# A change to a kernel

A Trainium2 kernel in Tile. Each change is traced through the code before it is run; then its result is given, and at the end why.

## The inputs

From the reference program:

~~~python
D_MODEL = 1024
BATCH = 1
SEQ = 1024
DEPTH = 1
DILATED_PATTERNS = ((128, 1), (512, 4), (2048, 16))
N_GROUPS = len(DILATED_PATTERNS)
HEADS_PER_GROUP = 4
N_HEADS_A = N_GROUPS * HEADS_PER_GROUP
HEAD_DIM = 128
QKV_WIDTH = N_HEADS_A * HEAD_DIM
ATTN_OUT = HEADS_PER_GROUP * HEAD_DIM
CONV_DIM = D_MODEL
CONV_WIDTH = 31
D_FF = 2816
FFN_CONV_WIDTH = 3
N_BUCKETS = 32
MAX_DISTANCE = 2048
IN_WIDTH = 3 * QKV_WIDTH + 2 * CONV_DIM + 2 * D_MODEL
RMS_EPS = 1e-6
LN_EPS = 1e-5
NEG_INF = -1e30
kernel_name = "hybrid_dilated_attn_conformer_convffn"
_drawn_inputs = setup_inputs
def setup_inputs(seed: int = 0) -> dict:
    key = jax.random.key(seed)
    ks = jax.random.split(key, 24)
    f32 = jnp.float32
    nrm = lambda k, shape, scale: jax.random.normal(k, shape, f32) * scale
    gain = lambda k, shape: 1.0 + 0.05 * jax.random.normal(k, shape, f32)
    return {
        "x": jax.random.normal(ks[0], (BATCH, SEQ, D_MODEL), f32),
        "w_in": nrm(ks[1], (DEPTH, D_MODEL, IN_WIDTH), D_MODEL ** -0.5),
        "b_gate": nrm(ks[2], (DEPTH, 2 * D_MODEL), 0.02),
        "rel_bias": nrm(ks[3], (N_BUCKETS, N_HEADS_A), 0.5),
        "w_attn_out": nrm(ks[4], (DEPTH, ATTN_OUT, D_MODEL), ATTN_OUT ** -0.5),
        "conv_dw_w": nrm(ks[5], (DEPTH, CONV_WIDTH, CONV_DIM), CONV_WIDTH ** -0.5),
        "conv_dw_b": nrm(ks[6], (DEPTH, CONV_DIM), 0.02),
        "conv_ln_g": gain(ks[7], (DEPTH, CONV_DIM)),
        "conv_ln_b": nrm(ks[8], (DEPTH, CONV_DIM), 0.02),
        "conv_pw_w": nrm(ks[9], (DEPTH, CONV_DIM, D_MODEL), CONV_DIM ** -0.5),
        "w_out": nrm(ks[10], (DEPTH, D_MODEL, D_MODEL), D_MODEL ** -0.5),
        "norm_mix_pre": gain(ks[11], (DEPTH, D_MODEL)),
        "norm_mix_post": gain(ks[12], (DEPTH, D_MODEL)),
        "norm_ffn_pre": gain(ks[13], (DEPTH, D_MODEL)),
        "norm_ffn_post": gain(ks[14], (DEPTH, D_MODEL)),
        "w_up": nrm(ks[15], (DEPTH, D_MODEL, 2 * D_FF), D_MODEL ** -0.5),
        "ffn_conv_w": nrm(ks[16], (DEPTH, FFN_CONV_WIDTH, 2 * D_FF), FFN_CONV_WIDTH ** -0.5),
        "ffn_conv_b": nrm(ks[17], (DEPTH, 2 * D_FF), 0.02),
        "w_down": nrm(ks[18], (DEPTH, D_FF, D_MODEL), D_FF ** -0.5),
    }
def setup_inputs(seed=0):
    import zlib
    import numpy as np
    out = dict(_drawn_inputs(seed))
    spreads = {}
    factors = {'b_gate': 8.0, 'conv_ln_b': 3.492, 'ffn_conv_b': 3.476}
    for name, (base, spread) in spreads.items():
        noise = np.random.default_rng([zlib.crc32(name.encode()), seed]).standard_normal(out[name].shape)
        drawn = base * np.exp(spread * noise) if base else spread * noise
        out[name] = __import__('jax').numpy.asarray(drawn.astype(out[name].dtype))
    for name, factor in factors.items():
        out[name] = (out[name] * factor).astype(out[name].dtype)
    return out
~~~

## The kernel

This version passes the check below. Parts that the changes do not touch are left out, as marked.

~~~python
import math
from contextlib import ExitStack
import numpy as np
import concourse.bass as bass
import concourse.tile as tile
from concourse import mybir
from concourse.masks import make_identity
from concourse._compat import with_exitstack
F32 = mybir.dt.float32
F32R = mybir.dt.float32r
I32 = mybir.dt.int32
AF = mybir.ActivationFunctionType
ALU = mybir.AluOpType
AX = mybir.AxisListType
P = 128
S = 1024
D = 1024
KC = D // P
NT = S // P
NH = 4
HD = 128
DFF = 2816
NF = DFF // P
TAPS = 31
RMS_EPS = 1e-6
LN_EPS = 1e-5
MASK = 1e30
LAG = 2000
QSCALE = HD ** -0.5
DILATION = (1, 4, 16)
BW = (384, 384, 256)
BOFF = (0, 384, 768)
BCOLS = 1024
def t5_bucket(dist):
    dist = np.asarray(dist)
    d = np.maximum(dist, 1).astype(np.float32)
    large = 16 + (np.log(d / np.float32(16)) / np.float32(math.log(2048 / 16)) * np.float32(16)).astype(np.int32)
    return np.where(dist < 16, dist, np.minimum(large, 31))
def bias_selector():
    sel = np.zeros((33, BCOLS), np.float32)
    sel[32] = MASK
    for g, r in enumerate(DILATION):
        for x in range(BW[g]):
            if g < 2:
                rel = 255 - x
                ok = 0 <= rel <= 128
            else:
                delta = 127 - x
                rel = delta // 2
                ok = delta >= 0 and delta % 2 == 0
            if ok:
                sel[32, BOFF[g] + x] = 0.0
                sel[int(t5_bucket(rel * r)), BOFF[g] + x] = -1.0
    return sel
def score_tiles(g):
    out = []
    for n in range(NT):
        first = n == 0 if g == 0 else n % 2 == 0 if g == 1 else True
        if first:
            out.append((n * P, P, P if g < 2 else 0))
        else:
            out.append(((n - 1) * P, 2 * P, 0))
    return out
@with_exitstack
def trunk_kernel(ctx: ExitStack, tc: tile.TileContext, a, out):
    nc = tc.nc
    PSUM = bass.MemoryType.PSUM
    const = ctx.enter_context(tc.tile_pool(name="const", bufs=1))
    wpool = ctx.enter_context(tc.tile_pool(name="wpool", bufs=1))
    dpool = ctx.enter_context(tc.tile_pool(name="dpool", bufs=31))
    psum = ctx.enter_context(tc.tile_pool(name="psum", bufs=1, space=PSUM))
    dram = ctx.enter_context(tc.tile_pool(name="dram", bufs=1, space=bass.MemoryType.DRAM))
    def pp_tile():
        return psum.tile([P, S], F32, tag="pp", name="pp", bufs=2)
    banks = [0]
    def ps_tile(shape=(P, 512), tag=None):
        if tag is None:
            tag = ("ps", "pt", "ps", "po")[banks[0] % 4]
            banks[0] += 1
        return psum.tile(list(shape), F32, tag=tag, name=tag, bufs=2 if tag == "ps" else 1)
    n_tiles = [0]
    def dt(dtype=F32, shape=(P, S)):
        n_tiles[0] += 1
        return dpool.tile(list(shape), dtype, tag="d", name=f"d{n_tiles[0]}", uniquify=True)
    def f(ap):
        return ap.bitcast(F32)
    ident = const.tile([P, P], F32, name="ident")
    make_identity(nc, ident)
    mix_g = const.tile([P, KC], F32, name="mix_g")
    ffn_g = const.tile([P, KC], F32, name="ffn_g")
    conv_w = const.tile([P, KC, TAPS], F32, name="conv_w")
    conv_b = const.tile([P, KC], F32, name="conv_b")
    gate_b = const.tile([P, 2 * KC], F32, name="gate_b")
    ffn_w = const.tile([P, 2 * NF, 3], F32, name="ffn_w")
    ffn_b = const.tile([P, 2 * NF], F32, name="ffn_b")
    def small_loads():
        nc.scalar.dma_start(ffn_g, a["ffn_g"])
        nc.scalar.dma_start(conv_w, a["conv_w"])
        nc.scalar.dma_start(conv_b, a["conv_b"])
        nc.scalar.dma_start(gate_b, a["gate_b"])
        nc.scalar.dma_start(ffn_w, a["ffn_w"])
        nc.scalar.dma_start(ffn_b, a["ffn_b"])
    def rsqrt_of(ss, scale, eps, pool, tag, n=1):
        h = pool.tile([P, n], F32, tag=f"{tag}h", name=f"{tag}h", bufs=2)
        y = pool.tile([P, n], F32, tag=f"{tag}y", name=f"{tag}y", bufs=2)
        t = pool.tile([P, n], F32, tag=f"{tag}t", name=f"{tag}t", bufs=2)
        nc.vector.tensor_scalar(h, ss, scale, eps, op0=ALU.mult, op1=ALU.add)
        nc.vector.tensor_scalar(t.bitcast(I32), h.bitcast(I32), 1, None, op0=ALU.logical_shift_right)
        nc.vector.tensor_scalar(y.bitcast(I32), t.bitcast(I32), -1.0, float(0x5F3759DF - (1 << 31)),
                                op0=ALU.mult, op1=ALU.add)
        nc.vector.tensor_scalar(h, h, 0.5, None, op0=ALU.mult)
        for _ in range(3):
            if n == 1:
                nc.vector.scalar_tensor_tensor(t, y, h, y, op0=ALU.mult, op1=ALU.mult)
            else:
                nc.vector.tensor_mul(t, y, y)
                nc.vector.tensor_mul(t, t, h)
            nc.vector.scalar_tensor_tensor(y, t, 1.5, y, op0=ALU.subtract, op1=ALU.mult)
        return y
    def transposed(rows, parts, gain, tag=None):
        n = len(rows)
        for k in range(KC):
            pt = ps_tile((P, n, P), tag)
            for t in range(n):
                nc.tensor.transpose(pt[:, t, :], rows[t][:, k * P:(k + 1) * P], ident)
            pt = pt.rearrange("p a b -> p (a b)")
            hi, lo = parts(k)
            nc.scalar.activation(hi, pt, AF.Copy, scale=gain[:, k:k + 1])
            nc.vector.scalar_tensor_tensor(lo, pt, gain[:, k:k + 1], f(hi), op0=ALU.mult, op1=ALU.subtract)
    def split(raw, shape, pool, tag, bufs):
        hi = pool.tile(list(shape), F32R, tag=f"{tag}h", name=f"{tag}h", bufs=bufs)
        lo = pool.tile(list(shape), F32R, tag=f"{tag}l", name=f"{tag}l", bufs=bufs)
        nc.scalar.copy(hi, raw)
        nc.vector.tensor_sub(lo, raw, f(hi))
        return hi, lo
    def load_pair(src, groups):
        res = []
        for g in range(groups):
            raw = wpool.tile([P, 2, 256], F32, tag="wr", name="wr", bufs=3)
            nc.sync.dma_start(raw, src[g])
            res.append(split(raw, (P, 2, 256), wpool, "w", 7))
        return res
    def load_v(g, k):
        raw = wpool.tile([P, NH * HD], F32, tag="wr", name="wr", bufs=3)
        nc.sync.dma_start(raw, a["w_v"][g, k])
        return split(raw, (P, NH * HD), wpool, "w", 7)
    def mm3(ps, lh, ll, rh, rl, first, last):
        nc.tensor.matmul(ps, lh, rh, start=first, stop=False)
        nc.tensor.matmul(ps, lh, rl, start=False, stop=False)
        nc.tensor.matmul(ps, ll, rh, start=False, stop=last)
    def project(w, c, x, ps, halves=(0, 1)):
        nk = 2 * len(w)
        cs = slice(c * P, c * P + P)
        for h in halves:
            for k in range(nk):
                wh, wl = w[k // 2]
                xh, xl = x(k, h)
                mm3(ps[:, h * 512:h * 512 + 512], wh[:, k % 2, cs], wl[:, k % 2, cs], xh, xl, k == 0, k == nk - 1)
    with ExitStack() as mix:
        hTh, hTl = [], []
        def full(xh, xl):
            return lambda k, h: (xh[k][:, h * 512:h * 512 + 512], xl[k][:, h * 512:h * 512 + 512])
        h_in = full(hTh, hTl)
        with tc.tile_pool(name="xs", bufs=1) as xs:
            xt = [dt() for _ in range(NT)]
            for i in range(NT):
                nc.sync.dma_start(xt[i], a["x"][i * P:(i + 1) * P, :])
            nc.scalar.dma_start(mix_g, a["mix_g"])
            hTh += [dt(F32R) for _ in range(KC)]
            hTl += [dt(F32R) for _ in range(KC)]
            first_w = None
            for T0, n in ((0, 1), (1, 3), (4, 4)):
                rows = xt[T0:T0 + n]
                ss = xs.tile([P, 4], F32, tag="ss", name="ss", bufs=2)
                for t in range(n):
                    sq = xs.tile([P, D], F32, tag="sq", name="sq", bufs=2)
                    nc.scalar.activation(sq, rows[t], AF.Square, accum_out=ss[:, t:t + 1])
                r = rsqrt_of(ss[:, :n], 1.0 / D, RMS_EPS, xs, f"rx{n}", n)
                for t in range(n):
                    if n == 4 and t == 3:
                        nc.scalar.mul(rows[t], rows[t], r[:, t:t + 1])
                    else:
                        nc.vector.tensor_scalar(rows[t], rows[t], r[:, t:t + 1], None, op0=ALU.mult)
                ts = slice(T0 * P, (T0 + n) * P)
                transposed(rows, lambda k: (hTh[k][:, ts], hTl[k][:, ts]), mix_g)
                if not first_w:
                    first_w = [load_v(0, k) for k in range(4)]
            small_loads()
        convn = dram.tile([S, D], F32, name="convn")
        oscr = dram.tile([S, 3, NH, HD], F32, name="oscr")
        mscr = dram.tile([S, 3, NH, 2], F32, name="mscr")
        sigc = dram.tile([KC, P, S], F32, name="sigc")
        vscr = dram.tile([12, BCOLS], F32, name="vscr")
        bscr = dram.tile([12, P, BW[0]], F32, name="bscr")
        with tc.tile_pool(name="att", bufs=1) as att:
            relb = att.tile([33, 12], F32, name="relb")
            sel = att.tile([33, BCOLS], F32, tag="cin", name="sel", bufs=2)
            vrow = att.tile([12, BCOLS], F32, tag="cin", name="vrow", bufs=2)
# ... lines 199 to 201 left out
            for h in range(2):
                pv = ps_tile()
                nc.tensor.matmul(pv[:12, :], relb, sel[:, h * 512:(h + 1) * 512], start=True, stop=True)
                nc.vector.tensor_copy(vrow[:, h * 512:(h + 1) * 512], pv[:12, :])
            nc.scalar.dma_start(vscr, vrow)
# ... lines 207 to 211 left out
            def conv(m, cin):
                acc = att.tile([P, S], F32, tag="acc", name="acc", bufs=2)
                with tc.high_priority(offset=-LAG):
                    nc.vector.tensor_scalar(acc, cin[:, 0:S], conv_w[:, m, 0:1], conv_b[:, m:m + 1],
                                            op0=ALU.mult, op1=ALU.add)
                    for k in range(1, TAPS):
                        nc.vector.scalar_tensor_tensor(acc, cin[:, k:k + S], conv_w[:, m, k:k + 1], acc,
                                                       op0=ALU.mult, op1=ALU.add)
                ready.append((m, cin, acc))
            def conv_out():
                m, nat, acc = ready.pop(0)
                for q in range(2):
                    pt = ps_tile((P, 4, P), "pt")
                    for k in range(4):
                        nc.tensor.transpose(pt[:, k, :], acc[:, (4 * q + k) * P:(4 * q + k + 1) * P], ident)
                    nc.scalar.copy(nat[:, q * 512:(q + 1) * 512], pt.rearrange("p a b -> p (a b)"))
                nc.gpsimd.dma_start(
                    convn.rearrange("(n p) (m c) -> p n m c", p=P, c=P)[:, :, m, :],
                    nat[:, 0:S].rearrange("p (n c) -> p n c", c=P))
            def glu(m):
                w = load_pair(a["w_glu"][m], 4)
                pv, pg = pp_tile(), pp_tile()
                cin = att.tile([P, TAPS - 1 + S], F32, tag="cin", name="cin", bufs=2)
                project(w, 1, h_in, pg)
                nc.scalar.activation(cin[:, TAPS - 1:], pg, AF.Sigmoid)
                project(w, 0, h_in, pv)
                nc.vector.memset(cin[:, 0:TAPS - 1], 0.0)
                nc.vector.tensor_mul(cin[:, TAPS - 1:], pv, cin[:, TAPS - 1:])
                conv(m, cin)
            def perm(ap, g):
                if g == 0:
                    return ap
                r = 4 if g == 1 else 8
                return ap.rearrange("p (i r) -> p r i", r=r)
            def blocks(ap, g):
                if g == 0:
                    return ap
                r = 4 if g == 1 else 8
                return ap.rearrange("p (r i) -> p r i", r=r)
            def values_of(g):
                vt = [dt(F32R, (P, NH, 2, HD)) for _ in range(NT)]
                st = 1 if g == 0 else 4 if g == 1 else 8
                for half in range(2):
                    pv = [pp_tile() for _ in range(2)]
                    for k in range(KC):
                        wh, wl = first_w[k] if (g, half) == (0, 0) and k < 4 else load_v(g, k)
                        for t4 in range(4):
                            T = half * 4 + t4
# ... lines 260 to 271 left out
            def head(g, j, vt, n_out):
                bt = att.tile([P, 256], F32, tag="bias", name="bias", bufs=2)
# ... lines 274 to 291 left out
            def core(g, j, bt, qk, vt):
                tiles = score_tiles(g)
                steps = list(range(0, NT, 2))
                ost = att.tile([P, NT, HD], F32, tag="ost", name="ost", bufs=2)
                ml = att.tile([P, NT, 2], F32, tag="ml", name="ml", bufs=2)
                def scores(T2):
                    qh, ql, kh, kl = qk
                    ps = ps_tile((P, 2, 256), "ps")
                    for t in range(2):
                        k0, nk, b0 = tiles[T2 + t]
                        qs = slice((T2 + t) * P, (T2 + t + 1) * P)
                        ks = slice(k0, k0 + nk)
                        mm3(ps[:, t, :nk], qh[:, qs], ql[:, qs], kh[:, ks], kl[:, ks], True, True)
                    return ps
                def softmax(T2, ps):
                    sn = att.tile([P, 2, 256], F32, tag="sn", name="sn", bufs=2)
                    pe = att.tile([P, 2, 256], F32, tag="pe", name="pe", bufs=2)
                    for t in range(2):
                        k0, nk, b0 = tiles[T2 + t]
                        nc.vector.tensor_tensor_reduce(
                            out=sn[:, t, :nk], in0=ps[:, t, :nk], in1=bt[:, b0:b0 + nk], scale=1.0,
                            scalar=3e38, op0=ALU.add, op1=ALU.min, accum_out=ml[:, T2 + t, 0:1])
                        nc.scalar.activation(pe[:, t, :nk], sn[:, t, :nk], AF.Exp, bias=ml[:, T2 + t, 0:1],
                                             scale=-1.0, accum_out=ml[:, T2 + t, 1:2])
                    return pe
                def values(T2, pe):
                    idx = [(t, b) for t in range(2) for b in range(tiles[T2 + t][1] // P)]
                    n = len(idx)
                    pt = ps_tile((P, 4, P), "pt")
                    for i, (t, b) in enumerate(idx):
                        nc.tensor.transpose(pt[:, i, :], pe[:, t, b * P:(b + 1) * P], ident)
                    th = att.tile([P, 4, P], F32R, tag="th", name="th", bufs=2)
                    tl = att.tile([P, 4, P], F32R, tag="tl", name="tl", bufs=2)
                    nc.scalar.copy(th[:, :n, :], pt[:, :n, :])
                    nc.vector.tensor_sub(tl[:, :n, :], pt[:, :n, :], f(th[:, :n, :]))
                    po = ps_tile((P, 2, 2 * HD), "po")
# ... lines 328 to 339 left out
                def spill():
                    for scr, src in ((oscr, ost), (mscr, ml)):
                        if g == 0:
                            dst = scr.rearrange("(n q) g j e -> q n g j e", q=P)[:, :, g, j, :]
                            nc.gpsimd.dma_start(dst, src)
                        elif g == 1:
                            dst = scr.rearrange("(n q r) g j e -> q r n g j e", n=2, r=4)
                            for r in range(4):
                                nc.gpsimd.dma_start(dst[:, r, :, g, j, :], src[:, 2 * r:2 * r + 2, :])
                        else:
                            dst = scr.rearrange("(q b) g j e -> q b g j e", b=8)[:, :, g, j, :]
                            nc.gpsimd.dma_start(dst, src)
# ... lines 352 to 366 left out
            def gates(mp, which, sink):
                w = load_pair(a["w_gate"][which * 4 + mp], 4)
                for c in range(2):
                    m = 2 * mp + c
                    pg = pp_tile()
                    project(w, c, h_in, pg)
                    sg = dt()
                    nc.scalar.activation(sg, pg, AF.Sigmoid, bias=gate_b[:, which * KC + m:which * KC + m + 1])
                    sink(m, sg)
# ... lines 376 to 379 left out
        with tc.tile_pool(name="mid", bufs=1) as mid:
            ln_g = mid.tile([P, KC], F32, name="ln_g")
            ln_b = mid.tile([P, KC], F32, name="ln_b")
            nc.scalar.dma_start(ln_g, a["ln_g"])
            nc.scalar.dma_start(ln_b, a["ln_b"])
            def nat_tile():
                return mid.tile([P, S], F32, tag="nat", name="nat", bufs=5)
            mls = mid.tile([P, NT, 3, NH, 2], F32, name="mls")
            beta = mid.tile([P, NT, 3, NH], F32, name="beta")
            wsum = mid.tile([P, NT, NH], F32, name="wsum")
# ... lines 390 to 405 left out
            def merge(n):
# ... lines 407 to 409 left out
                ld = mid.tile([P, 3, NH, HD], F32, tag="ld", name="ld", bufs=2)
                nc.sync.dma_start(ld, oscr[n * P:(n + 1) * P])
                for g in range(3):
                    nc.vector.tensor_mul(ld[:, g], ld[:, g], beta[:, n, g].unsqueeze(2).to_broadcast((P, NH, HD)))
                nc.vector.tensor_add(ld[:, 0], ld[:, 0], ld[:, 1])
                nc.vector.tensor_add(ld[:, 0], ld[:, 0], ld[:, 2])
                pt = ps_tile((P, 4, P))
                for j in range(NH):
                    nc.tensor.transpose(pt[:, j, :], ld[:, 0, j, :], ident)
                cs = slice(n * P, (n + 1) * P)
                for j in range(NH):
                    nc.scalar.copy(aTh[j][:, cs], pt[:, j, :])
                    nc.vector.tensor_sub(aTl[j][:, cs], pt[:, j, :], f(aTh[j][:, cs]))
            weights()
            ga = {}
# ... lines 425 to 429 left out
            def norm_half(h):
                nat = []
                for t in range(4 * h, 4 * h + 4):
                    x = nat_tile()
                    nc.sync.dma_start(x, convn[t * P:(t + 1) * P, :])
                    st = mid.tile([P, 2, 6], F32, tag="st", name="st", bufs=2)
                    mv = mid.tile([P, 2], F32, tag="mv", name="mv", bufs=2)
# ... lines 437 to 440 left out
                    nc.vector.tensor_scalar(x, x, mv[:, 0:1], r, op0=ALU.subtract, op1=ALU.mult)
                    nat.append(x)
                for k in range(KC):
                    pt = ps_tile((P, 4, P))
                    for t in range(4):
                        nc.tensor.transpose(pt[:, t, :], nat[t][:, k * P:(k + 1) * P], ident)
                    s = mid.tile([P, 512], F32, tag="s", name="s", bufs=2)
                    nc.scalar.activation(s, pt.rearrange("p a b -> p (a b)"), AF.Silu,
                                         scale=ln_g[:, k:k + 1], bias=ln_b[:, k:k + 1])
                    cT[k, h] = dt(F32R, (P, 2, 512))
                    nc.scalar.copy(cT[k, h][:, 0], s)
                    nc.vector.tensor_sub(cT[k, h][:, 1], s, f(cT[k, h][:, 0]))
            def y_a(mp):
                w = load_pair(a["w_attn_out"][mp], 2)
                for c in range(2):
                    py = pp_tile()
                    project(w, c, full(aTh, aTl), py)
                    nc.vector.tensor_mul(ga[2 * mp + c], py, ga[2 * mp + c])
            y_a(0)
# ... lines 460 to 465 left out
            for mp in range(4):
                w = load_pair(a["conv_pw"][mp], 4)
                for c in range(2):
                    m = 2 * mp + c
                    gc = nat_tile()
                    nc.sync.dma_start(gc, sigc[m])
                    py = pp_tile()
                    project(w, c, lambda k, h: (cT[k, h][:, 0], cT[k, h][:, 1]), py)
                    for h in range(2):
                        mT[m, h] = dt(F32R, (P, 2, 512))
                        ts = slice(h * 512, h * 512 + 512)
                        nc.vector.tensor_mul(gc[:, ts], py[:, ts], gc[:, ts])
                        nc.vector.tensor_add(gc[:, ts], gc[:, ts], ga[m][:, ts])
                        nc.scalar.copy(mT[m, h][:, 0], gc[:, ts])
                        nc.vector.tensor_sub(mT[m, h][:, 1], gc[:, ts], f(mT[m, h][:, 0]))
        x2s = dram.tile([S, D], F32, name="x2s")
        h2T = {}
        with tc.tile_pool(name="res", bufs=1) as res:
            post = res.tile([P, D], F32, name="post")
            nc.scalar.dma_start(post, a["norm_mix_post"].to_broadcast((P, D)))
            wo = {}
            for q in range(2):
                for k in range(KC):
                    raw = wpool.tile([P, 512], F32, tag="wr", name="wr", bufs=3)
                    nc.sync.dma_start(raw, a["w_out"][k * P:(k + 1) * P, q * 512:(q + 1) * 512])
                    if q == 0 and k < 7:
                        wo[k, q] = split(raw, (P, 512), wpool, "w", 7)
                    else:
                        t = dt(F32R, (P, 2, 512))
                        nc.scalar.copy(t[:, 0], raw)
                        nc.vector.tensor_sub(t[:, 1], raw, f(t[:, 0]))
                        wo[k, q] = (t[:, 0], t[:, 1])
            def nat2(tag, bufs):
                return res.tile([P, D], F32, tag=tag, name=tag, bufs=bufs)
            for h in range(2):
                h2 = []
                for t in range(4):
                    T = 4 * h + t
                    xr = nat2("xr", 2)
                    nc.sync.dma_start(xr, a["x"][T * P:(T + 1) * P, :])
                    po = pp_tile()
                    ts = slice(t * P, (t + 1) * P)
                    for q in range(2):
                        for k in range(KC):
                            mm3(po[:, q * 512:(q + 1) * 512], mT[k, h][:, 0, ts], mT[k, h][:, 1, ts], *wo[k, q],
                                k == 0, k == KC - 1)
                    y = nat2("y", 5)
                    ss = res.tile([P, 4], F32, tag="ss", name="ss", bufs=2)
                    cols = [slice(q * 512, q * 512 + 512) for q in range(2)]
                    if T < NT - 1:
                        oc = nat2("oc", 1)
                        for cs in cols:
                            nc.scalar.copy(oc[:, cs], po[:, cs])
                        po = oc
                    for q, cs in enumerate(cols):
                        nc.scalar.activation(y[:, cs], po[:, cs], AF.Square, accum_out=ss[:, q:q + 1])
                    nc.vector.tensor_add(ss[:, 0:1], ss[:, 0:1], ss[:, 1:2])
                    r = rsqrt_of(ss[:, 0:1], 1.0 / D, RMS_EPS, res, "ro")
                    for q, cs in enumerate(cols):
                        nc.vector.scalar_tensor_tensor(y[:, cs], po[:, cs], r, post[:, cs], op0=ALU.mult, op1=ALU.mult)
                        nc.vector.tensor_add(xr[:, cs], y[:, cs], xr[:, cs])
                        nc.scalar.activation(y[:, cs], xr[:, cs], AF.Square, accum_out=ss[:, 2 + q:3 + q])
                    nc.gpsimd.dma_start(x2s[T * P:(T + 1) * P, :], xr)
                    nc.vector.tensor_add(ss[:, 2:3], ss[:, 2:3], ss[:, 3:4])
                    r2 = rsqrt_of(ss[:, 2:3], 1.0 / D, RMS_EPS, res, "rp")
                    nc.vector.tensor_scalar(y, xr, r2, None, op0=ALU.mult)
                    h2.append(y)
                for k in range(KC):
                    h2T[k, h] = dt(F32R, (P, 2, 512))
                transposed(h2, lambda k: (h2T[k, h][:, 0], h2T[k, h][:, 1]), ffn_g)
    with tc.tile_pool(name="ffn", bufs=1) as ffn:
        def h2_in(k, h):
            return h2T[k, h][:, 0], h2T[k, h][:, 1]
        acc = []
        fT = {}
        G = 2
        def conv3(ps, c, o, lo, hi):
            nc.scalar.activation(o[:, lo:hi], ps[:, lo:hi], AF.Identity, scale=ffn_w[:, c, 2:3], bias=ffn_b[:, c:c + 1])
            for k in (1, 0):
                d = 2 - k
                b = max(lo, d)
                nc.vector.scalar_tensor_tensor(o[:, b:hi], ps[:, b - d:hi - d], ffn_w[:, c, k:k + 1], o[:, b:hi],
                                               op0=ALU.mult, op1=ALU.add)
        def up(j, cuts=1):
            w = load_pair(a["w_up"][j], 4)
            pu = [pp_tile() for _ in range(2)]
            u = [ffn.tile([P, S], F32, tag="u", name="u", bufs=4) for _ in range(2)]
            fT[j] = fh, fl = dt(F32R), dt(F32R)
            n = S // cuts
            for lo in range(0, S, n):
                ts = slice(lo, lo + n)
                for c in range(2):
                    project(w, c, h2_in, pu[c], range(2 // cuts) if lo == 0 else (1,))
                    src = pu[c]
                    if j == 0:
                        src = ffn.tile([P, S], F32, tag="u", name="u", bufs=4)
                        (nc.vector.tensor_copy if c else nc.scalar.copy)(src, pu[c])
                    conv3(src, c * NF + j, u[c], lo, lo + n)
                nc.scalar.activation(u[0][:, ts], u[0][:, ts], AF.Gelu_apprx_tanh)
                nc.vector.tensor_mul(u[0][:, ts], u[0][:, ts], u[1][:, ts])
                nc.scalar.copy(fh[:, ts], u[0][:, ts])
                nc.vector.tensor_sub(fl[:, ts], u[0][:, ts], f(fh[:, ts]))
        post = ffn.tile([P, D], F32, name="post")
        nc.scalar.dma_start(post, a["norm_ffn_post"].to_broadcast((P, D)))
        def finish(T):
            o = acc[T]
            xr = ffn.tile([P, D], F32, tag="u", name="u", bufs=4)
            nc.sync.dma_start(xr, x2s[T * P:(T + 1) * P, :])
            ss = ffn.tile([P, 2], F32, tag="ss", name="ss", bufs=2)
            sq = pp_tile()
            cols = [slice(q * 512, q * 512 + 512) for q in range(2)]
            for q, cs in enumerate(cols):
                nc.scalar.activation(sq[:, cs], o[:, cs], AF.Square, accum_out=ss[:, q:q + 1])
                nc.vector.tensor_mul(o[:, cs], o[:, cs], post[:, cs])
            nc.vector.tensor_add(ss[:, 0:1], ss[:, 0:1], ss[:, 1:2])
            r = rsqrt_of(ss[:, 0:1], 1.0 / D, RMS_EPS, ffn, "rf")
            for cs in cols:
                nc.vector.scalar_tensor_tensor(o[:, cs], o[:, cs], r, xr[:, cs], op0=ALU.mult, op1=ALU.add)
                nc.sync.dma_start(out[T * P:(T + 1) * P, cs], o[:, cs])
        def down(ks, first=False, last=False):
            wd = {}
            for q in range(2):
                for n, k in enumerate(ks):
                    raw = wpool.tile([P, 512], F32, tag="wr", name="wr", bufs=3)
                    nc.sync.dma_start(raw, a["w_down"][k * P:(k + 1) * P, q * 512:(q + 1) * 512])
                    wd[k, q] = split(raw, (P, 512), *((ffn, "wd", 4) if n < G else (wpool, "w", 7)))
            for T in range(NT):
                ts = slice(T * P, (T + 1) * P)
                if first:
                    acc.append(dt() if T else ffn.tile([P, D], F32, name="acc0"))
                for q in range(2):
                    po = ps_tile()
                    for k in ks:
                        mm3(po, fT[k][0][:, ts], fT[k][1][:, ts], *wd[k, q], k == ks[0], k == ks[-1])
                    o = acc[T][:, q * 512:(q + 1) * 512]
                    if first:
                        nc.vector.tensor_copy(o, po)
                    else:
                        nc.vector.tensor_add(o, o, po)
                if last:
                    finish(T)
        groups = [list(range(k, k + G)) for k in range(0, NF, G)]
        for n, ks in enumerate(groups):
            for k in ks:
                up(k, 2 if k == NF - 1 else 1)
            if 0 < n < len(groups) - 1:
                down(groups[n - 1], first=n == 1)
        down(groups[-2] + groups[-1], last=True)
def _pairs(w, cols):
    K, N = w.shape
    blk = w.reshape(K // 256, 2, P, N // P, P)
    out = []
    for c0, c1 in cols:
        out.append(np.stack([blk[:, :, :, c0], blk[:, :, :, c1]], axis=3).transpose(0, 2, 1, 3, 4))
    return np.ascontiguousarray(np.stack(out).reshape(len(cols), K // 256, P, 2, 256))
_OUT = ((1, S, D), "float32")
def _layout(i):
    w_in = i["w_in"][0]
    b = {"v": 24, "c_val": 36, "c_gate": 44, "g_a": 52, "g_c": 60}
    def vec(v):
        return np.ascontiguousarray(v.reshape(-1, P).T)
    two = [(2 * m, 2 * m + 1) for m in range(4)]
    return {
        "x": i["x"][0],
        "mix_g": vec(i["norm_mix_pre"][0]), "norm_mix_post": i["norm_mix_post"],
        "ffn_g": vec(i["norm_ffn_pre"][0]), "norm_ffn_post": i["norm_ffn_post"],
        "rel_bias": i["rel_bias"], "sel": bias_selector(),
        "w_glu": _pairs(w_in, [(b["c_val"] + m, b["c_gate"] + m) for m in range(KC)]),
        "w_qk": _pairs(w_in, [(h, 12 + h) for h in range(12)]),
        "w_v": np.ascontiguousarray(w_in[:, b["v"] * P:(b["v"] + 12) * P].reshape(KC, P, 3, 512).transpose(2, 0, 1, 3)),
        "w_gate": _pairs(w_in, [(b["g_a"] + m, b["g_a"] + m + 1) for m in range(0, 16, 2)]),
        "w_attn_out": _pairs(i["w_attn_out"][0], two),
        "conv_pw": _pairs(i["conv_pw_w"][0], two),
        "w_out": i["w_out"][0],
        "w_up": _pairs(i["w_up"][0], [(j, NF + j) for j in range(NF)]),
        "w_down": i["w_down"][0],
        "gate_b": vec(i["b_gate"][0]),
        "conv_w": np.ascontiguousarray(i["conv_dw_w"][0].reshape(TAPS, KC, P).transpose(2, 1, 0)),
        "conv_b": vec(i["conv_dw_b"][0]), "ln_g": vec(i["conv_ln_g"][0]), "ln_b": vec(i["conv_ln_b"][0]),
        "ffn_w": np.ascontiguousarray(i["ffn_conv_w"][0].reshape(3, 2 * NF, P).transpose(2, 1, 0)),
        "ffn_b": vec(i["ffn_conv_b"][0]),
    }
def kernel(**inputs):
    import concourse.bacc as bacc
    from concourse.bass_utils import run_bass_kernel_spmd
    nc = bacc.Bacc("TRN2", target_bir_lowering=False, num_devices=1)
    arrays, a = {}, {}
    for name, v in _layout({k: np.asarray(v) for k, v in inputs.items()}).items():
        v = np.ascontiguousarray(v)
        arrays[f"in_{name}_dram"] = v
        a[name] = nc.dram_tensor(f"in_{name}_dram", v.shape, mybir.dt.from_np(v.dtype), kind="ExternalInput").ap()
    out = nc.dram_tensor("out_0_dram", _OUT[0], mybir.dt.from_np(np.dtype(_OUT[1])), kind="ExternalOutput").ap()
    with tile.TileContext(nc, schedule_with_timeline_sim=True) as tc:
        trunk_kernel(tc, a, out[0])
    r = run_bass_kernel_spmd(nc, [arrays], core_ids=[0])
    return r.results[0]["out_0_dram"]
~~~

## The check

Each version is built for the chip and then run in the instruction-level simulator with its race detector on. The run must end, and the outputs must be finite and agree with the reference within bounds. A version can fail by a data race, a semaphore race, a deadlock, NaN or inf, wrong values, a read of memory that it has not written, or a refusal by the build. The simulator fills memory that was never written with NaN and refuses most reads of bytes that still belong to an earlier tile. Tile gives a tile its slot at its first write; tiles of one tag take their slots in the order in which the code first writes them, while other ready work may be reordered; a deadlock over slots is found when the kernel is built.

## Change 1, to the kernel above

~~~diff
--- before.py
+++ after.py
@@ -117,6 +117,27 @@
                 nc.vector.tensor_mul(t, t, h)
             nc.vector.scalar_tensor_tensor(y, t, 1.5, y, op0=ALU.subtract, op1=ALU.mult)
         return y
+    def strassen_rows(b11, b21, pt12, pt22, gain12, gain22, temp, make):
+        def parts(x):
+            t = make()
+            nc.scalar.copy(t[:, 0], x)
+            nc.vector.tensor_sub(t[:, 1], x, f(t[:, 0]))
+            return t
+        b12, b22 = temp("x12"), temp("x22")
+        nc.scalar.activation(b12, pt12, AF.Copy, scale=gain12)
+        nc.scalar.activation(b22, pt22, AF.Copy, scale=gain22)
+        out = {"B22": parts(b22), "B12": parts(b12)}
+        t1, t3, t2 = temp("x1"), temp("x3"), temp("x2")
+        nc.gpsimd.tensor_sub(t3, b22, b12)
+        nc.vector.tensor_sub(t1, b12, f(b11[:, 0]))
+        nc.vector.tensor_sub(t1, t1, f(b11[:, 1]))
+        out["T1"] = parts(t1)
+        out["T3"] = parts(t3)
+        nc.vector.tensor_sub(t2, b22, t1)
+        out["T2"] = parts(t2)
+        nc.vector.tensor_sub(t2, f(b21[:, 0]), t2)
+        nc.vector.tensor_add(t2, t2, f(b21[:, 1]))
+        return out, lambda: parts(t2)
     def transposed(rows, parts, gain, tag=None):
         n = len(rows)
         for k in range(KC):
@@ -136,12 +157,12 @@
     def load_pair(src, groups):
         res = []
         for g in range(groups):
-            raw = wpool.tile([P, 2, 256], F32, tag="wr", name="wr", bufs=3)
+            raw = wpool.tile([P, 2, 256], F32, tag="wr", name="wr", bufs=4)
             nc.sync.dma_start(raw, src[g])
             res.append(split(raw, (P, 2, 256), wpool, "w", 7))
         return res
     def load_v(g, k):
-        raw = wpool.tile([P, NH * HD], F32, tag="wr", name="wr", bufs=3)
+        raw = wpool.tile([P, NH * HD], F32, tag="wr", name="wr", bufs=4)
         nc.sync.dma_start(raw, a["w_v"][g, k])
         return split(raw, (P, NH * HD), wpool, "w", 7)
     def mm3(ps, lh, ll, rh, rl, first, last):
@@ -479,14 +500,14 @@
                         nc.scalar.copy(mT[m, h][:, 0], gc[:, ts])
                         nc.vector.tensor_sub(mT[m, h][:, 1], gc[:, ts], f(mT[m, h][:, 0]))
         x2s = dram.tile([S, D], F32, name="x2s")
-        h2T = {}
+        h2T, X = {}, {}
         with tc.tile_pool(name="res", bufs=1) as res:
             post = res.tile([P, D], F32, name="post")
             nc.scalar.dma_start(post, a["norm_mix_post"].to_broadcast((P, D)))
             wo = {}
             for q in range(2):
                 for k in range(KC):
-                    raw = wpool.tile([P, 512], F32, tag="wr", name="wr", bufs=3)
+                    raw = wpool.tile([P, 512], F32, tag="wr", name="wr", bufs=4)
                     nc.sync.dma_start(raw, a["w_out"][k * P:(k + 1) * P, q * 512:(q + 1) * 512])
                     if q == 0 and k < 7:
                         wo[k, q] = split(raw, (P, 512), wpool, "w", 7)
@@ -530,87 +551,154 @@
                     r2 = rsqrt_of(ss[:, 2:3], 1.0 / D, RMS_EPS, res, "rp")
                     nc.vector.tensor_scalar(y, xr, r2, None, op0=ALU.mult)
                     h2.append(y)
-                for k in range(KC):
-                    h2T[k, h] = dt(F32R, (P, 2, 512))
-                transposed(h2, lambda k: (h2T[k, h][:, 0], h2T[k, h][:, 1]), ffn_g)
+                if h == 0:
+                    for k in range(KC):
+                        h2T[k] = dt(F32R, (P, 2, 512))
+                    transposed(h2, lambda k: (h2T[k][:, 0], h2T[k][:, 1]), ffn_g)
+                    continue
+                temps = {"x12": ("xr", 0), "x22": ("xr", 1), "x1": ("oc", 0), "x2": ("oc", 1)}
+                last = []
+                for k in range(4):
+                    pair = [ps_tile((P, 4, P), tag) for tag in ("pt", "po")]
+                    for n, pt in enumerate(pair):
+                        for t in range(4):
+                            c = (k + 4 * n) * P
+                            nc.tensor.transpose(pt[:, t, :], h2[t][:, c:c + P], ident)
+                    wide = {"xr": nat2("xr", 2), "oc": nat2("oc", 1)}
+                    third = res.tile([P, 512], F32, tag="x3", name="x3", bufs=2)
+                    def temp(name):
+                        if name == "x3":
+                            return third
+                        tag, n = temps[name]
+                        return wide[tag][:, n * 512:(n + 1) * 512]
+                    p12, p22 = (pt.rearrange("p a b -> p (a b)") for pt in pair)
+                    more, t4 = strassen_rows(h2T[k], h2T[k + 4], p12, p22, ffn_g[:, k:k + 1],
+                                             ffn_g[:, k + 4:k + 5], temp, lambda: dt(F32R, (P, 2, 512)))
+                    for name, tile_ in more.items():
+                        X[name, k] = tile_
+                    X["B11", k], X["B21", k] = h2T[k], h2T[k + 4]
+                    X["T4", k] = t4()
     with tc.tile_pool(name="ffn", bufs=1) as ffn:
-        def h2_in(k, h):
-            return h2T[k, h][:, 0], h2T[k, h][:, 1]
-        acc = []
-        fT = {}
-        G = 2
-        def conv3(ps, c, o, lo, hi):
-            nc.scalar.activation(o[:, lo:hi], ps[:, lo:hi], AF.Identity, scale=ffn_w[:, c, 2:3], bias=ffn_b[:, c:c + 1])
+        fscr = dram.tile([NF, 2, P, 2, 512], F32, name="fscr")
+        def u_tile():
+            return ffn.tile([P, S], F32, tag="u", name="u", bufs=6)
+        def conv3(src, c):
+            o = u_tile()
+            nc.scalar.activation(o, src, AF.Identity, scale=ffn_w[:, c, 2:3], bias=ffn_b[:, c:c + 1])
             for k in (1, 0):
                 d = 2 - k
-                b = max(lo, d)
-                nc.vector.scalar_tensor_tensor(o[:, b:hi], ps[:, b - d:hi - d], ffn_w[:, c, k:k + 1], o[:, b:hi],
+                nc.vector.scalar_tensor_tensor(o[:, d:], src[:, :S - d], ffn_w[:, c, k:k + 1], o[:, d:],
                                                op0=ALU.mult, op1=ALU.add)
-        def up(j, cuts=1):
-            w = load_pair(a["w_up"][j], 4)
-            pu = [pp_tile() for _ in range(2)]
-            u = [ffn.tile([P, S], F32, tag="u", name="u", bufs=4) for _ in range(2)]
-            fT[j] = fh, fl = dt(F32R), dt(F32R)
-            n = S // cuts
-            for lo in range(0, S, n):
-                ts = slice(lo, lo + n)
-                for c in range(2):
-                    project(w, c, h2_in, pu[c], range(2 // cuts) if lo == 0 else (1,))
-                    src = pu[c]
-                    if j == 0:
-                        src = ffn.tile([P, S], F32, tag="u", name="u", bufs=4)
-                        (nc.vector.tensor_copy if c else nc.scalar.copy)(src, pu[c])
-                    conv3(src, c * NF + j, u[c], lo, lo + n)
-                nc.scalar.activation(u[0][:, ts], u[0][:, ts], AF.Gelu_apprx_tanh)
-                nc.vector.tensor_mul(u[0][:, ts], u[0][:, ts], u[1][:, ts])
-                nc.scalar.copy(fh[:, ts], u[0][:, ts])
-                nc.vector.tensor_sub(fl[:, ts], u[0][:, ts], f(fh[:, ts]))
+            return o
+        def gated(j, gate, val):
+            og, ov = conv3(gate, j), conv3(val, NF + j)
+            nc.scalar.activation(og, og, AF.Gelu_apprx_tanh)
+            nc.vector.tensor_mul(og, og, ov)
+            nc.scalar.copy(ov.bitcast(F32R), og)
+            nc.vector.tensor_sub(og.bitcast(F32R), og, ov)
+            for n, src in enumerate((ov, og)):
+                nc.gpsimd.dma_start(fscr[j, :, :, n, :].rearrange("h p c -> p h c"),
+                                    src.rearrange("p (h c) -> p h c", h=2))
+        def quadrant(j, q):
+            raw = wpool.tile([P, 512], F32, tag="wr", name="wr", bufs=4)
+            nc.sync.dma_start(raw, a["w_up"][j, q])
+            return raw
+        def wsplit(raw):
+            return split(raw, (P, 512), wpool, "w", 7)
+        def product(ps, w, x, first=True):
+            for k in range(4):
+                cs = slice(k * P, k * P + P)
+                mm3(ps, w[0][:, cs], w[1][:, cs], X[x, k][:, 0], X[x, k][:, 1], first and k == 0, k == 3)
+        def up_plain(js):
+            us = {(j, c): u_tile() for j in js for c in range(2)}
+            pps = {c: pp_tile() for c in range(2)}
+            for h in range(2):
+                for n, j in enumerate(js):
+                    for c in range(2):
+                        ps = pps[c][:, h * 512:(h + 1) * 512] if n == 0 else ps_tile(tag="ps")
+                        for kh in range(2):
+                            product(ps, wsplit(quadrant(j, 2 * c + kh)), ("B11", "B21", "B12", "B22")[2 * h + kh], kh == 0)
+                        dst = us[j, c][:, h * 512:(h + 1) * 512]
+                        (nc.vector.tensor_copy if c else nc.scalar.copy)(dst, ps)
+            for j in js:
+                gated(j, us[j, 0], us[j, 1])
+        def up(j):
+            a11, a21, a22, a12 = (quadrant(j, q) for q in (0, 2, 3, 1))
+            s1, s2, s3, s4 = (ffn.tile([P, 512], F32, tag="ws", name="ws", bufs=4) for _ in range(4))
+            nc.gpsimd.tensor_add(s1, a21, a22)
+            nc.gpsimd.tensor_sub(s2, s1, a11)
+            nc.gpsimd.tensor_sub(s3, a11, a21)
+            nc.gpsimd.tensor_sub(s4, a12, s2)
+            b12, b3 = pp_tile(), ps_tile(tag="ps")
+            b1, b2 = b12[:, 0:512], b12[:, 512:1024]
+            gate, val = u_tile(), u_tile()
+            p5 = ffn.tile([P, 512], F32, tag="p5", name="p5", bufs=2)
+            product(b1, wsplit(a11), "B11")
+            product(b3, wsplit(s1), "T1")
+            nc.scalar.copy(b2, b1)
+            nc.scalar.copy(p5, b3)
+            product(b2, wsplit(s2), "T2", False)
+            product(b1, wsplit(a12), "B21", False)
+            nc.scalar.copy(b3, b2)
+            nc.scalar.copy(gate[:, 0:512], b1)
+            product(b2, wsplit(s3), "T3", False)
+            product(b3, wsplit(s4), "B22", False)
+            nc.vector.tensor_add(val[:, 512:1024], b2, p5)
+            product(b2, wsplit(a22), "T4", False)
+            nc.vector.tensor_add(gate[:, 512:1024], b3, p5)
+            nc.scalar.copy(val[:, 0:512], b2)
+            gated(j, gate, val)
+        up_plain((0, 1))
+        for j in range(2, NF):
+            up(j)
         post = ffn.tile([P, D], F32, name="post")
         nc.scalar.dma_start(post, a["norm_ffn_post"].to_broadcast((P, D)))
-        def finish(T):
-            o = acc[T]
-            xr = ffn.tile([P, D], F32, tag="u", name="u", bufs=4)
+        cols = [slice(q * 512, q * 512 + 512) for q in range(2)]
+        def finish(T, banks):
+            xr = u_tile()
             nc.sync.dma_start(xr, x2s[T * P:(T + 1) * P, :])
+            o = u_tile()
+            nc.scalar.copy(o[:, cols[0]], banks[0])
+            nc.vector.tensor_copy(o[:, cols[1]], banks[1])
             ss = ffn.tile([P, 2], F32, tag="ss", name="ss", bufs=2)
-            sq = pp_tile()
-            cols = [slice(q * 512, q * 512 + 512) for q in range(2)]
             for q, cs in enumerate(cols):
-                nc.scalar.activation(sq[:, cs], o[:, cs], AF.Square, accum_out=ss[:, q:q + 1])
+                sq = ffn.tile([P, 512], F32, tag="ws", name="sq", bufs=4)
+                nc.scalar.activation(sq, o[:, cs], AF.Square, accum_out=ss[:, q:q + 1])
                 nc.vector.tensor_mul(o[:, cs], o[:, cs], post[:, cs])
             nc.vector.tensor_add(ss[:, 0:1], ss[:, 0:1], ss[:, 1:2])
             r = rsqrt_of(ss[:, 0:1], 1.0 / D, RMS_EPS, ffn, "rf")
             for cs in cols:
                 nc.vector.scalar_tensor_tensor(o[:, cs], o[:, cs], r, xr[:, cs], op0=ALU.mult, op1=ALU.add)
                 nc.sync.dma_start(out[T * P:(T + 1) * P, cs], o[:, cs])
-        def down(ks, first=False, last=False):
-            wd = {}
-            for q in range(2):
-                for n, k in enumerate(ks):
-                    raw = wpool.tile([P, 512], F32, tag="wr", name="wr", bufs=3)
-                    nc.sync.dma_start(raw, a["w_down"][k * P:(k + 1) * P, q * 512:(q + 1) * 512])
-                    wd[k, q] = split(raw, (P, 512), *((ffn, "wd", 4) if n < G else (wpool, "w", 7)))
-            for T in range(NT):
-                ts = slice(T * P, (T + 1) * P)
-                if first:
-                    acc.append(dt() if T else ffn.tile([P, D], F32, name="acc0"))
+        def down(h, late=3):
+            wide = [pp_tile() for _ in range(2)]
+            banks = [[w[:, cs] for cs in cols] for w in wide]
+            banks += [[ps_tile(tag="ps") for _ in range(2)], [ps_tile(tag=tag) for tag in ("pt", "po")]]
+            def load(k):
+                ft = dt(F32R, (P, 2, 512))
+                nc.sync.dma_start(f(ft), fscr[k, h])
+                w = []
+                for cs in cols:
+                    raw = wpool.tile([P, 512], F32, tag="wr", name="wr", bufs=4)
+                    nc.sync.dma_start(raw, a["w_down"][k * P:(k + 1) * P, cs])
+                    w.append(wsplit(raw))
+                return ft, w
+            def step(t, k, ft, w):
+                ts = slice(t * P, (t + 1) * P)
                 for q in range(2):
-                    po = ps_tile()
-                    for k in ks:
-                        mm3(po, fT[k][0][:, ts], fT[k][1][:, ts], *wd[k, q], k == ks[0], k == ks[-1])
-                    o = acc[T][:, q * 512:(q + 1) * 512]
-                    if first:
-                        nc.vector.tensor_copy(o, po)
-                    else:
-                        nc.vector.tensor_add(o, o, po)
-                if last:
-                    finish(T)
-        groups = [list(range(k, k + G)) for k in range(0, NF, G)]
-        for n, ks in enumerate(groups):
-            for k in ks:
-                up(k, 2 if k == NF - 1 else 1)
-            if 0 < n < len(groups) - 1:
-                down(groups[n - 1], first=n == 1)
-        down(groups[-2] + groups[-1], last=True)
+                    mm3(banks[t][q], ft[:, 0, ts], ft[:, 1, ts], *w[q], k == 0, k == NF - 1)
+            order = (3, 2, 0, 1)
+            for k in range(NF - late):
+                fw = load(k)
+                for t in order:
+                    step(t, k, *fw)
+            fws = [(k, load(k)) for k in range(NF - late, NF)]
+            for t in order:
+                for k, fw in fws:
+                    step(t, k, *fw)
+                finish(4 * h + t, banks[t])
+        down(0)
+        down(1)
 def _pairs(w, cols):
     K, N = w.shape
     blk = w.reshape(K // 256, 2, P, N // P, P)
@@ -618,6 +706,10 @@
     for c0, c1 in cols:
         out.append(np.stack([blk[:, :, :, c0], blk[:, :, :, c1]], axis=3).transpose(0, 2, 1, 3, 4))
     return np.ascontiguousarray(np.stack(out).reshape(len(cols), K // 256, P, 2, 256))
+def _quads(w, cols):
+    blk = w.reshape(2, 4, P, w.shape[1] // P, P)
+    out = [blk[:, :, :, c].transpose(0, 2, 1, 3).reshape(2, P, 512) for pair in cols for c in pair]
+    return np.ascontiguousarray(np.stack(out).reshape(len(cols), 4, P, 512))
 _OUT = ((1, S, D), "float32")
 def _layout(i):
     w_in = i["w_in"][0]
@@ -637,7 +729,7 @@
         "w_attn_out": _pairs(i["w_attn_out"][0], two),
         "conv_pw": _pairs(i["conv_pw_w"][0], two),
         "w_out": i["w_out"][0],
-        "w_up": _pairs(i["w_up"][0], [(j, NF + j) for j in range(NF)]),
+        "w_up": _quads(i["w_up"][0], [(j, NF + j) for j in range(NF)]),
         "w_down": i["w_down"][0],
         "gate_b": vec(i["b_gate"][0]),
         "conv_w": np.ascontiguousarray(i["conv_dw_w"][0].reshape(TAPS, KC, P).transpose(2, 1, 0)),
~~~

### Trace

1. The diff in order.
- `strassen_rows` is new. It writes five temporaries and six (hi, lo) pairs made by `make`.
- Tag `wr` goes from 3 to 4 bufs.
- In `res`, half 0 keeps eight `h2T` tiles. Half 1 uses tags `pt`, `po`, `xr`, `oc`, `x3` and fills `X`.
- `ffn` is rewritten: `fscr` in DRAM, tag `u` at 6, new tags `ws` and `p5`, and `up_plain`, `up`, `finish`, `down`.
- `_quads` lays out `w_up`.

2. Layout. `w.reshape(2, 4, P, ., P)` indexes k-half, block, row, column block, inner column. One `blk[:, :, :, c]` is (2,4,128,128), transposed and reshaped to (2,128,512). The 44 of these reshape to (22,4,128,512), so q = 2*c + kh. Then `(0, 2, 3, 1)` yields a11 = gate/k0, a21 = val/k0, a22 = val/k1, a12 = gate/k1. `product` takes `w[0][:, cs]` for block k, which agrees with the layout.

3. Algebra. S1=A21+A22, S2=S1-A11, S3=A11-A21, S4=A12-S2. T1=B12-B11, T3=B22-B12, T2=B22-T1. The last `t2` is B21hi - T2 + B21lo = B21 - T2.
- b1 = A11·B11; b3 = S1·T1, saved in `p5`.
- b2 = copy of b1, plus S2·T2, giving U2.
- b1 += A12·B21 gives C11, stored in `gate[:, 0:512]`.
- b3 = copy of U2, plus S4·B22; with `p5` it is C12, stored in `gate[:, 512:1024]`.
- b2 += S3·T3; with `p5` it is C22, stored in `val[:, 512:1024]`.
- b2 += A22·(B21-T2) is C21, stored in `val[:, 0:512]`.

These are Winograd's four outputs with consistent signs, and the `p5` read precedes the next write of nothing else in that slot.

4. Do the accumulations on b2 meet set written-bits? `nc.scalar.copy(b2, b1)` seeds it, then `product(b2, ..., "T2", False)` has start False throughout. The Trainium skill's PSUM page says ScalarE writes leave the bits alone, and a matmul without the first flag adds only where the bit is set. `up_plain` takes both pp slots for n == 0 and writes both 512-column halves on 128 partitions, with start at kh == 0, k == 0. Every bit in all four pp banks is therefore set. In `up`, only b1 (the lower bank) gets start True, and that clear covers one 2 KiB bank; its twelve matmuls set the bits again. b2 is bank-aligned at byte 2048 and keeps its bits for j = 2, 3, ..., 21. b3 has its own start in `product(b3, ..., "T1")` before being reseeded. No stale data is added.

5. Engine legality. Every gpsimd add or subtract has SBUF operands (`wr`, `ws`, `xr`, `x3`). `tensor_add(val..., b2, p5)` has one PSUM input. The ScalarE PSUM-to-PSUM copies are fp32. Copies, products and adds on the same banks are dependencies Tile orders.

6. Do slots of tag `d` suffice? `bufs=31`. At half 1, `mT[., 1]` (8) and nine `wo` tiles go free after the T = 7 matmuls. The eight `h2T` tiles stay live as B11 and B21. Each k adds B22, B12, T1, T3, T2, T4: 24 over four trips. That is 32, one more than 31. The 32nd is T4 at k = 3.

7. Is that a cycle? `up` never reads B12; the only readers are in `up_plain`, at h = 1. T4[3]'s first write needs a B12 release, so `up_plain` must run while that copy is held back. It first writes no `d` tile, so the order within the tag does not bar it. It reads B11, B21, B12 and B22, all written earlier. It needs `wr`, `w`, pp, ps and four `u` tiles. Its h = 1 ps tiles need the h = 0 ps tiles evacuated into `u`, so `u` must not wait for T4[3].

8. `u` lies in `ffn`, which takes over the space of `res`. While T4[3] waits, its source `t2` holds the `oc` slot. By order of first use, `res` is `post` 0–4096, `xr` to 12288, `y` to 32768, `ss` to 32832, then `oc`. In `ffn`, `u` is 0–24576, over `post`, `xr` and `y`. `post` is done at T = 7; `y` after the k = 3 transposes; `xr` after B12, B22, T1, T3 and T2 are formed. None needs T4[3]. `ws` reaches 32768; `p5` at 32768–36864 overlaps `oc`, but is first needed in `up(2)`, after `up_plain` has freed B12. So the wait resolves if space is handed over by overlapping addresses. If a pool had to be wholly released first, it would be a cycle; the printed lines do not settle this.

9. Other slots. In `up`, four raws fill `wr`; a22 is held to the last product, and later raws merely wait. Seven `wsplit` calls fit 7. `u` holds gate, val, og, ov, with two spare; `up_plain` holds four plus og, ov, exactly 6. In `down`, the last three loads hold six `w` pairs of 7. PSUM uses pp 4 + ps 2 + pt + po = 8 banks. `down(1)` opens with t = 3, the banks finished first, then 2, 0, 1. The orders match, so no inversion appears.

10. Temporaries in `res`. x12 and x22 are halves of one `xr` tile, x1 and x2 halves of one `oc`. Each half is written before it is read, and `oc` with one buffer is released per k after T4. `last` is unused.

11. Space in bytes. const 2400, wpool 36864, dpool 126976: 166240. `res` adds 4096+8192+20480+4096+4096+448 = 41408, giving 207648 against about 212,800. `ffn` is 41216. The printed `att` tiles are 43456, giving 209696, about 3,100 below the limit; omitted lines of `head` and `core` could add tiles, so that margin is not fully visible.

12. `fscr`. `gated` writes hi (`ov`) to index 0 and lo (`og`) to index 1 for both halves. `load` reads `fscr[k, h]` as (128,2,512), a DRAM tile whose write-then-read order Tile carries. `f(ft)` keeps the DMA free of a cast, which the Trainium skill's DMA page allows only on the GpSimd path, while this load is on sync. The values were rounded to float32r on writing. Whether the builder accepts DMA-fed float32r operands, the Trainium skill does not say. `in0` and output of the last subtract are the same addresses, elementwise.

13. `conv3` covers columns d..1023 from `src[:, :S - d]`, with gate and val in sequence order. `finish` has `sq` in `ws` and reads fully written `o`. Row T = 4h + t matches `ft[:, 0, ts]`.

14. Weighing. No wrong value, unset bit or unwritten read appeared. The riskiest new access is T4[3], the 32nd tile over 31 slots; B12's last read in `up_plain`, which needs only `u` space clear of `oc`, closes it. Next is the seeded b2, closed by `up_plain` writing both pp slots in full. The forecast is a pass, with a slot deadlock at build as the main alternative.

Verdict before the run: it passes the check (chance of passing: 64 in 100).

### Result

The version deadlocked.

~~~text
DeadlockException: Deadlock detected!
Tile ps_9434 (needed by I-9441, InstMatmult from kernel.py::169) is waiting for a slot of tag 'ps' (without tag= or offset=, a tile's tag is its name) of pool 'psum' (bufs=2); all of that tag's slots are held by ps_9284, ps_9322.
Tile wh_9493 (needed by I-9495, InstTensorCopy from kernel.py::154) is waiting for a slot of tag 'wh' (without tag= or offset=, a tile's tag is its name) of pool 'wpool' (bufs=7); all of that tag's slots are held by wh_9362, wh_9380, wh_9399, wh_9417, wh_9437, wh_9455, wh_9475.
Tile wr_9544 (needed by I-9545, InstDMACopy from kernel.py::604) is waiting for a slot of tag 'wr' (without tag= or offset=, a tile's tag is its name) of pool 'wpool' (bufs=4); all of that tag's slots are held by wr_9491, wr_9538, wr_9540, wr_9542.
Tile d193_9196 (needed by I-9197, InstTensorCopy from kernel.py::123) is waiting for a slot of tag 'd' of pool 'dpool' (bufs=31); all of that tag's slots are held by d162_8606, d163_8607, d164_8608, d165_8609, d166_8610, d167_8611, d168_8612, d169_8613, d170_9058, d171_9061, d172_9067, d173_9070, d174_9074, d175_9079, d176_9097, d177_9100, d178_9106, d179_9109, d180_9113, d181_9118, d182_9136, d183_9139, d184_9145, d185_9148, d186_9152, d187_9157, d188_9175, d189_9178, d190_9184, d191_9187, d192_9191.
If the tiles on a line above must be live at the same time, raise bufs= for their tag or give some of them another tag.
  line 750, in kernel: with tile.TileContext(nc, schedule_with_timeline_sim=True) as tc:
~~~

## Trying a fix

Steps 6 to 8 count and condition it. d193_9196 is T4 at k = 3, behind d162 to d192. Its source `t2` keeps `res` open, and ps_9284 and ps_9322, the h = 0 banks, stay unevacuated into `u`, likely for want of `ffn` space. T4[3] must be built after `up_plain`.

~~~diff
--- before.py
+++ after.py
@@ -578,5 +578,6 @@
                         X[name, k] = tile_
                     X["B11", k], X["B21", k] = h2T[k], h2T[k + 4]
-                    X["T4", k] = t4()
+                    if k < 3:
+                        X["T4", k] = t4()
     with tc.tile_pool(name="ffn", bufs=1) as ffn:
         fscr = dram.tile([NF, 2, P, 2, 512], F32, name="fscr")
@@ -650,4 +651,12 @@
             gated(j, gate, val)
         up_plain((0, 1))
+        b21, t2 = X["B21", 3], X["T2", 3]
+        t4 = ffn.tile([P, 512], F32, tag="ws", name="t4", bufs=4)
+        nc.vector.tensor_sub(t4, f(b21[:, 0]), f(t2[:, 0]))
+        nc.vector.tensor_sub(t4, t4, f(t2[:, 1]))
+        nc.vector.tensor_add(t4, t4, f(b21[:, 1]))
+        X["T4", 3] = dt(F32R, (P, 2, 512))
+        nc.scalar.copy(X["T4", 3][:, 0], t4)
+        nc.vector.tensor_sub(X["T4", 3][:, 1], t4, f(X["T4", 3][:, 0]))
         for j in range(2, NF):
             up(j)
~~~

Half 1 then needs 8 + 23 = 31 `d` tiles, so `res` finishes without `up_plain`. T4[3] takes a slot that B12 frees after its last read, and is formed from the pairs B21 and T2, which stay live. The temporary shares tag `ws`, so no space total grows. The added rounding is of fp32 size. The remaining risk is a later fault that the deadlock hid, such as the float32r operands that `load` brings in by DMA. Chance of passing: 80 in 100.

The patched version stopped with an error in the simulator.

~~~text
RuntimeError: I-9231: start=False matmul into pp_9205 outside an open accumulation group in that PSUM bank (none started, already stopped, or the data belongs to another group): missing start=True?
~~~

### A second try, on top of the first

The deadlock is gone, and a second fault that it hid shows. pp_9205 is `pps[0]` of `up_plain`. Recounted from its creation, its first `product` runs as I-9213 to I-9224, and I-9231 is the first matmul of the second, at kh = 1. `product` passes `k == 3` as `last` on every call, so the kh = 0 call closes the group and the kh = 1 call, with `first` False, finds none open. `up` has the same slip: A12 continues b1 after its stop, and b2 and b3 are seeded by `nc.scalar.copy`, which opens no group. Written-bits do not cure that. `up_plain` needs one stop, at kh = 1. In `up` each of the seven products needs its own group, with the shared sums added on VectorE in `gate` and `val`.

~~~diff
--- before.py
+++ after.py
@@ -607,8 +607,8 @@
         def wsplit(raw):
             return split(raw, (P, 512), wpool, "w", 7)
-        def product(ps, w, x, first=True):
+        def product(ps, w, x, first=True, last=True):
             for k in range(4):
                 cs = slice(k * P, k * P + P)
-                mm3(ps, w[0][:, cs], w[1][:, cs], X[x, k][:, 0], X[x, k][:, 1], first and k == 0, k == 3)
+                mm3(ps, w[0][:, cs], w[1][:, cs], X[x, k][:, 0], X[x, k][:, 1], first and k == 0, last and k == 3)
         def up_plain(js):
             us = {(j, c): u_tile() for j in js for c in range(2)}
@@ -619,5 +619,6 @@
                         ps = pps[c][:, h * 512:(h + 1) * 512] if n == 0 else ps_tile(tag="ps")
                         for kh in range(2):
-                            product(ps, wsplit(quadrant(j, 2 * c + kh)), ("B11", "B21", "B12", "B22")[2 * h + kh], kh == 0)
+                            product(ps, wsplit(quadrant(j, 2 * c + kh)), ("B11", "B21", "B12", "B22")[2 * h + kh],
+                                    kh == 0, kh == 1)
                         dst = us[j, c][:, h * 512:(h + 1) * 512]
                         (nc.vector.tensor_copy if c else nc.scalar.copy)(dst, ps)
@@ -637,16 +638,18 @@
             product(b1, wsplit(a11), "B11")
             product(b3, wsplit(s1), "T1")
-            nc.scalar.copy(b2, b1)
+            nc.scalar.copy(gate[:, 0:512], b1)
             nc.scalar.copy(p5, b3)
-            product(b2, wsplit(s2), "T2", False)
-            product(b1, wsplit(a12), "B21", False)
-            nc.scalar.copy(b3, b2)
-            nc.scalar.copy(gate[:, 0:512], b1)
-            product(b2, wsplit(s3), "T3", False)
-            product(b3, wsplit(s4), "B22", False)
-            nc.vector.tensor_add(val[:, 512:1024], b2, p5)
-            product(b2, wsplit(a22), "T4", False)
-            nc.vector.tensor_add(gate[:, 512:1024], b3, p5)
-            nc.scalar.copy(val[:, 0:512], b2)
+            product(b2, wsplit(s2), "T2")
+            product(b1, wsplit(a12), "B21")
+            nc.vector.tensor_add(gate[:, 512:1024], b2, gate[:, 0:512])
+            nc.vector.tensor_add(gate[:, 0:512], b1, gate[:, 0:512])
+            product(b2, wsplit(s3), "T3")
+            product(b3, wsplit(s4), "B22")
+            nc.vector.tensor_add(val[:, 512:1024], b2, gate[:, 512:1024])
+            product(b2, wsplit(a22), "T4")
+            nc.vector.tensor_add(gate[:, 512:1024], b3, gate[:, 512:1024])
+            nc.vector.tensor_add(gate[:, 512:1024], gate[:, 512:1024], p5)
+            nc.vector.tensor_add(val[:, 0:512], b2, val[:, 512:1024])
+            nc.vector.tensor_add(val[:, 512:1024], val[:, 512:1024], p5)
             gated(j, gate, val)
         up_plain((0, 1))
~~~

Every group now opens with a start, closes with one stop and is read only when closed. The upper half of `gate` holds U2 until T3 and B22 have used it, and the upper half of `val` holds U2 + S3·T3 until C21 is formed. No tile is added, and each add reads at most one PSUM input. What remains is a fault further on: values, or the float32r tile that `load` fills by DMA. Chance of passing: 80 in 100.

The patched version passed the check.

The runs confirm that both faults are gone (simulator only, no chip). The patch cures them, but gives up the PSUM-seeded sums, which VectorE adds replace. In `up_plain` it only moves the stop flag, which has no observable effect on the hardware, so there the program computes the same and only the check is satisfied. Two claims go too far. "T4[3] must be built after `up_plain`": another free slot would do. "each of the seven products needs its own group": by the written-bits of step 4 the hardware does not need it. At k = 3 the last two `t2` steps are now dead.

## Why change 1 failed

By the first message, a tile waits until a slot of its tag is released, so a release must be reachable without the waiting tile. Before the change half 1 wrote eight `h2T` tiles, into slots that readers inside `res` could free. After it, `B12` is released only by `up_plain`, in the later pool `ffn`, and the 32nd tile waits for that.

By the second, the simulator wants an open group in its bank for a matmul with `start=False` as `mm3` issues it. Before the change `mm3` got its stop only at the last k of each sum.

On a chip. The build stops while the instructions are being ordered, so no program exists and nothing reaches a chip.

The trace in hindsight. Steps 6 and 7 found the 32nd tile and its only way out. Step 8 went wrong: "So the wait resolves if space is handed over by overlapping addresses" assumed both a byte-wise handover between pools and an address order that follows the `tile()` calls. `nc.scalar.copy(oc[:, cs], po[:, cs])` writes `oc` before the Square activation writes `y`, so by first write `oc` would lie at 12288–16384, under `u`. Its own last sentence left the cycle open, yet step 14 wrote that B12's last read "closes it". The messages do not settle which handover holds; with the release inside a later pool and the handover unknown, the deadlock should have weighed more in the forecast.

Step 4 followed only the written-bits and never asked where a group stops. `product` stops at `k == 3` in every call, so `up_plain`'s kh = 1 call continues a closed group, which the check refuses. That was to be read from one line.

Step 3's closing clause on `p5` says nothing usable.

To carry over. When a change leaves more live tiles than a tag has slots, follow the one release that could help through every tile its readers need, including space in a pool opened later. If that space waits on the blocked tile's own source, it is a deadlock; if it only may, the cycle is still open and a pass is not shown. When a sum in PSUM spans several calls, check start and stop of each call as well as the written-bits.
